# A change to a kernel

A Trainium2 kernel in raw Bass. Each change is traced through the code before it is run; then its result is given, and at the end why.

## The inputs

From the reference program:

~~~python
D_MODEL = 1024
BATCH = 1
SEQ = 256
DEPTH = 1
CHUNK = 64
N_MEM = 256
EPS = 1e-6
ROPE_THETA = 10000.0
RET_HEADS = 4
RET_DK = 64
RET_DV = 128
SWA_HEADS = 4
SWA_KV_HEADS = 2
SWA_DH = 64
SWA_WINDOW = 128
SWA_WIN_CHUNKS = SWA_WINDOW // CHUNK
MEM_HEADS = 4
MEM_DH = 64
N_EXPERTS = 32
TOP_K = 4
D_EXPERT = D_MODEL
SWIGLU_LIMIT = 7.0
SWIGLU_ALPHA = 1.702
MOE_BLOCK = 256
RET_QK_W = RET_HEADS * RET_DK
RET_V_W = RET_HEADS * RET_DV
SWA_Q_W = SWA_HEADS * SWA_DH
SWA_KV_W = SWA_KV_HEADS * SWA_DH
MEM_Q_W = MEM_HEADS * MEM_DH
MEM_KV_W = 2 * MEM_HEADS * MEM_DH
MIX_WIDTH = RET_V_W + SWA_Q_W + MEM_Q_W
IN_SPLITS = (RET_QK_W, RET_QK_W, RET_V_W, RET_V_W, SWA_Q_W, SWA_KV_W, SWA_KV_W, MEM_Q_W)
IN_WIDTH = RET_QK_W * 2 + RET_V_W * 2 + SWA_Q_W + SWA_KV_W * 2 + MEM_Q_W
kernel_name = "hybrid_retention_swa_memory_moe_block"
_drawn_inputs = setup_inputs
def setup_inputs(seed: int = 0) -> dict:
    key = jax.random.key(seed)
    ks = jax.random.split(key, 24)
    f32 = jnp.float32
    nrm = lambda k, shape, s: jax.random.normal(k, shape, f32) * s
    gain = lambda k, shape: 1.0 + 0.02 * jax.random.normal(k, shape, f32)
    x = jax.random.normal(ks[0], (BATCH, SEQ, D_MODEL), f32)
    mem = jax.random.normal(ks[1], (BATCH, N_MEM, D_MODEL), f32)
    offsets = jax.random.randint(ks[2], (BATCH, 1), 0, 64, dtype=jnp.int32) * CHUNK
    positions = (offsets + jnp.arange(SEQ, dtype=jnp.int32)[None, :]).astype(jnp.int32)
    return {
        "x": x,
        "mem": mem,
        "positions": positions,
        "g_mix": gain(ks[3], (DEPTH, D_MODEL)),
        "g_mem": gain(ks[4], (DEPTH, D_MODEL)),
        "w_in": nrm(ks[5], (DEPTH, D_MODEL, IN_WIDTH), D_MODEL ** -0.5),
        "w_mem_kv": nrm(ks[6], (DEPTH, D_MODEL, MEM_KV_W), D_MODEL ** -0.5),
        "swa_q_gain": gain(ks[7], (DEPTH, SWA_DH)),
        "swa_k_gain": gain(ks[8], (DEPTH, SWA_DH)),
        "swa_sinks": nrm(ks[9], (DEPTH, SWA_HEADS), 0.5),
        "mem_q_gain": gain(ks[10], (DEPTH, MEM_DH)),
        "mem_k_gain": gain(ks[11], (DEPTH, MEM_DH)),
        "w_out": nrm(ks[12], (DEPTH, MIX_WIDTH, D_MODEL), MIX_WIDTH ** -0.5),
        "g_ffn": gain(ks[13], (DEPTH, D_MODEL)),
        "w_router": nrm(ks[14], (DEPTH, D_MODEL, N_EXPERTS), D_MODEL ** -0.5),
        "b_router": nrm(ks[15], (DEPTH, N_EXPERTS), 0.01),
        "w_up": nrm(ks[16], (DEPTH, N_EXPERTS, D_MODEL, 2 * D_EXPERT), D_MODEL ** -0.5),
        "b_up": nrm(ks[17], (DEPTH, N_EXPERTS, 2 * D_EXPERT), 0.01),
        "w_down": nrm(ks[18], (DEPTH, N_EXPERTS, D_EXPERT, D_MODEL), D_EXPERT ** -0.5),
        "b_down": nrm(ks[19], (DEPTH, N_EXPERTS, D_MODEL), 0.01),
    }
def setup_inputs(seed=0):
    import zlib
    import numpy as np
    out = dict(_drawn_inputs(seed))
    spreads = {}
    factors = {'g_mem': 7.977,
     'swa_q_gain': 19.191,
     'swa_k_gain': 27.685,
     'swa_sinks': 8.0,
     'mem_q_gain': 6.196,
     'mem_k_gain': 5.577,
     'b_up': 36.727,
     'b_down': 42.49,
     'g_ffn': 4.505,
     'b_router': 7.242}
    for name, (base, spread) in spreads.items():
        noise = np.random.default_rng([zlib.crc32(name.encode()), seed]).standard_normal(out[name].shape)
        drawn = base * np.exp(spread * noise) if base else spread * noise
        out[name] = __import__('jax').numpy.asarray(drawn.astype(out[name].dtype))
    for name, factor in factors.items():
        out[name] = (out[name] * factor).astype(out[name].dtype)
    return out
~~~

## The kernel

This version passes the check below. Parts that the changes do not touch are left out, as marked.

~~~python
from contextlib import ExitStack
import numpy as np
import concourse.bass as bass
from concourse import mybir
P = 128
CHUNK = 64
EPS = 1e-6
ROPE_THETA = 10000.0
RET_HEADS, RET_DV = 4, 128
SWA_HEADS, SWA_KV_HEADS = 4, 2
MEM_HEADS = 4
DH = 64
TOP_K = 4
LIMIT = 7.0
ALPHA = 1.702
SCALE = DH ** -0.5
MASKED = -1e30
FAR = 1e9
GONE = 3.0e38
SLOTS = 64
RING = 12
SLOT_COLS = 4096
F32 = mybir.dt.float32
I32 = mybir.dt.int32
U32 = mybir.dt.uint32
ALU = mybir.AluOpType
ACT = mybir.ActivationFunctionType
AX_X = mybir.AxisListType.X
TWO_PI_HI = 6.28125
TWO_PI_MID = float(np.float32(np.round((2 * np.pi - TWO_PI_HI) * 2.0 ** 20) / 2.0 ** 20))
TWO_PI_LO = float(np.float32(2 * np.pi - TWO_PI_HI - TWO_PI_MID))
ROUND = 12582912.0
PI = float(np.float32(np.pi)) - 2.0 ** -22
CONST_WIDTHS = {"ident": P, "iota": SLOTS, "half": 2, "row": 18, "before": P, "inv": DH // 2, "band": 6, "dist": 3 * P}
CONST_AT = {}
CONST_COLS = 0
for _name, _width in CONST_WIDTHS.items():
    CONST_AT[_name] = (CONST_COLS, CONST_COLS + _width)
    CONST_COLS += _width
KEPT_CONSTS, EARLY_CONSTS = CONST_AT["row"][1], CONST_AT["before"][1]
ROW_WIDTHS = {"swa_q": DH, "swa_k": DH, "mem_q": DH, "mem_k": DH, "sinks": SWA_HEADS, "b_router": 32}
ROW_AT = {}
ROW_COLS = 0
for _name, _width in ROW_WIDTHS.items():
    ROW_AT[_name] = (ROW_COLS, ROW_COLS + _width)
    ROW_COLS += _width
def shape_constants(n_experts):
    c = np.zeros((P, CONST_COLS), np.float32)
    def put(name, a):
        lo, hi = CONST_AT[name]
        c[:a.shape[0], lo:hi] = a
    p = np.arange(P)
    put("ident", np.eye(P))
    dist, band = [], []
    for key0, frame0, frames in ((0, 0, 2 * P), (P, P, P)):
        m, n = key0 + p[:, None], frame0 + np.arange(frames)[None, :]
        dist.append(np.where(m // CHUNK <= n // CHUNK, np.abs(n - m), FAR))
    put("dist", np.concatenate(dist, 1))
    for frame0, keys in ((0, P), (P, 2 * P)):
        n, m = frame0 + p[:, None], np.arange(0, keys, CHUNK)[None, :]
        ahead = n // CHUNK - m // CHUNK
        band.append(np.where((ahead >= 0) & (ahead <= 1), 0.0, MASKED))
    put("band", np.concatenate(band, 1))
    inv = np.float32(ROPE_THETA) ** (-np.arange(0, DH, 2, dtype=np.float32) / np.float32(DH))
    put("inv", np.broadcast_to(inv.astype(np.float32), (P, DH // 2)))
    put("iota", np.broadcast_to(np.arange(SLOTS), (P, SLOTS)))
    put("before", p[:, None] < p[None, :])
    put("half", np.broadcast_to(np.arange(2), (P, 2)))
    pair = np.arange(18) % (n_experts // 2)
    put("row", p[:, None] % n_experts - 2.0 * pair[None, :])
    return c
def layer_kernel(nc, x, mem, x_turned, mem_turned, positions, w_mq, w_in, w_mem_kv, small_params, w_out_rows, w_router, w_moe, b_up,
                 b_down, constants, out):
    _, S, D = x.shape
    E = w_router.shape[2]
    F = b_up.shape[2] // 2
    TILES = S // P
    KD = D // P
    KF = F // P
    PAIRS = E // 2
    BLOCKS = S // SLOTS
    N = 512
    MQ_BANKS = RV_BANKS = RET_O_BANKS = (2, 7)
    MIXED_BANKS = (0, 1, 3, 4)
    HEAD_BANKS = (5, 6, 0, 1)
    RET_BANKS = (3, 2, 7, 4)
    H2_BANKS, H2_LAST = (2, 7, 5, 6), 3
    ROUTE_BANKS = (2, 5)
    FIRST_GATHER_BANKS, GATHER_BANKS = (6, 7), (1, 3)
    DOWN_BANKS, TURN_BANKS, BACK_BANK = (0, 2), (0, 1), 2
    RESULT_BANKS = (4, 5, 6, 7)
    assert (S, D, F, E) == (256, 1024, 1024, P // 4) and mem.shape[1] == S
    MIX_CHUNKS = 8
    UP_CHUNKS = KD
    DOWN_CHUNKS = KF // 2
    PAIR_CHUNKS = UP_CHUNKS + DOWN_CHUNKS
    TWOS = PAIR_CHUNKS // 2
    assert RING == PAIR_CHUNKS
    HALVED, SINGLES = 3, 10
    TWO_LOADS = [int(sum(3 if j < HALVED else 2 if j < SINGLES else 1.5 for j in (2 * d, 2 * d + 1))) for d in range(TWOS)]
    FIRST_PIECES = (0, 1, 2, 4, KD)
    GAIN_COLS = 3 * KD
    with ExitStack() as ctx:
        def sb(name, shape, dt=F32):
            return ctx.enter_context(nc.sbuf_tensor(name, shape, dt))
        def sem(name):
            return ctx.enter_context(nc.semaphore(name))
        psum = ctx.enter_context(nc.psum_tensor("psum", [P, 8, N], F32))
        everything = sb("everything", [P, RING * SLOT_COLS + 7896])
        count_i = everything[0:1, RING * SLOT_COLS + 7895:].bitcast(I32)
        ring = everything[:, 0:RING * SLOT_COLS].rearrange("p (s c) -> p s c", s=RING)
        at = [RING * SLOT_COLS]
        def carve(cols):
            at[0] += cols
            assert at[0] < everything.shape[1]
            return everything[:, at[0] - cols:at[0]]
        def tiles(a, t=TILES):
            return a.rearrange("p (t n) -> p t n", t=t)
        def taken(slot, *widths):
            at, parts = slot * SLOT_COLS, []
            for n in widths:
                parts.append(everything[:, at:at + n])
                at += n
            assert at <= (slot + 1) * SLOT_COLS
            return parts
        norm_gain = carve(GAIN_COLS)
        xy = carve(TILES * D).rearrange("p (t d) -> p t d", t=TILES)
        const = carve(KEPT_CONSTS)
        bup_rows = carve(N)
        gatesT = tiles(carve(TILES * P))
        gates = tiles(carve(TILES * E))
        place = tiles(carve(TILES * (BLOCKS * E + 2)))
        whose = carve(P)
        rs_ffn = carve(TILES)
        sel_and_gated = carve(2 * TILES * P)
        sel, gated = (tiles(a) for a in (sel_and_gated[:, 0:TILES * P], sel_and_gated[:, TILES * P:]))
        back = tiles(carve(TILES * P))
        expert_start = at[0]
        XT_cols, actT_cols, Y, sig = carve(KD * P), carve(KF * P), carve(D), carve(N)
        XT, actT = (a.rearrange("p (k s) -> p k s", k=KD) for a in (XT_cols, actT_cols))
        glu, lin = Y[:, 0:N], Y[:, N:2 * N]
        def borrowed(buffer, *widths):
            at, parts = 0, []
            for n in widths:
                parts.append(buffer[:, at:at + n])
                at += n
            assert at <= buffer.shape[1]
            return parts
        angle, cos2, sin2, cosr, sinr, pos_f = borrowed(XT_cols, 4 * TILES * (DH // 2), *[TILES * DH] * 4, TILES)
        angle = angle.rearrange("p (a t n) -> p a t n", a=4, t=TILES)
        cos2, sin2, cosr, sinr = (tiles(a) for a in (cos2, sin2, cosr, sinr))
        pos_i = pos_f.bitcast(I32)
        wr, param, router = borrowed(actT_cols, KD * E, ROW_COLS, TILES * E * 5 + SLOTS)
        wr = wr.rearrange("p (k e) -> p k e", k=KD)
        logits, chosen, spared, powers, spots = (tiles(router[:, i * TILES * E:(i + 1) * TILES * E]) for i in range(5))
        iota_one = router[:, TILES * E * 5:]
        ones, before, small, late_const = borrowed(Y, P, P, 224, CONST_COLS - EARLY_CONSTS)
        dist = late_const[:, CONST_AT["dist"][0] - EARLY_CONSTS:]
        swa_gain, = borrowed(sig, 6 * DH)
        swa_gain = swa_gain.rearrange("p (h d) -> p h d", h=6)
        w_mq_sb, mem_sb = taken(0, KD * 256, TILES * D)
        w_mq_sb = w_mq_sb.rearrange("p (k n) -> p k n", k=KD)
        mem_sb = mem_sb.rearrange("p (t d) -> p t d", t=TILES)
        w_group = [everything[:, n * SLOT_COLS:(n + 1) * SLOT_COLS] for n in (1, 2, 3, 9)]
        w_mem = everything[:, 10 * SLOT_COLS:11 * SLOT_COLS]
        memP, mqT, mkT, sqT, mk = taken(4, 2048, 512, 512, 512, 512)
        memT_cols, mv, decay = taken(5, KD * S, 512, RET_HEADS * 3 * P)
        rv, retP_cols, rqk, rkT = taken(6, 1024, RET_HEADS * 3 * P, 1024, 512)
        swaP, sv, sqk = taken(7, SWA_HEADS * 3 * P, 256, 768)
        rg, tmpA, tmpB, mq = taken(8, 1024, 1024, 1024, 512)
        catT, hT_cols = taken(11, 2048, KD * S)
        hT_and_gains = everything[:, 12 * SLOT_COLS - KD * S:12 * SLOT_COLS + GAIN_COLS]
        turns = rg[:, 512:512 + 2 * TILES * (DH // 2)].rearrange("p (a t n) -> p a t n", a=2, t=TILES)
        rope_r = tiles(retP_cols[:, 0:1024])
        retP, decay = (a.rearrange("p (h n) -> p h n", h=RET_HEADS) for a in (retP_cols, decay))
        rqT = mq.rearrange("p (g n) -> p g n", g=2)
        rkT, sqT, mqT, mkT = (a.rearrange("p (g n) -> p g n", g=2) for a in (rkT, sqT, mqT, mkT))
        rope_s = tiles(swaP[:, 0:768])
        swaP = swaP.rearrange("p (h n) -> p h n", h=SWA_HEADS)
        swaPT = hT_cols[:, 0:SWA_HEADS * 3 * P].rearrange("p (h n) -> p h n", h=SWA_HEADS)
        memP = memP.rearrange("p (h t n) -> p h t n", h=MEM_HEADS, t=TILES)
        memT, hT, catT = (a.rearrange("p (k n) -> p k n", k=KD) for a in (memT_cols, hT_cols, catT))
        memPT = memT.rearrange("p (h b) n -> p h b n", b=2)
        mk, mv, rv, rqk, sv, sqk, rg, mq = (tiles(a) for a in (mk, mv, rv, rqk, sv, sqk, rg, mq))
        skT = tmpB[:, 768:1024]
        w_group_sb = [a.rearrange("p (k n) -> p k n", k=KD) for a in w_group]
        w_mem_sb = w_mem.rearrange("p (k n) -> p k n", k=KD)
        w_out = (w_group[3], w_mem)
        w_out_sb = [a.rearrange("p (k n) -> p k n", k=KD) for a in w_out]
        slots = [ring[:, s, :] for s in range(RING)]
        two_slots = [ring[:, s:s + 2, :].rearrange("p s c -> p (s c)") for s in range(0, RING, 2)]
        used = [0]
        def cols(n):
            used[0] += n
            assert used[0] <= small.shape[1]
            return small[:, used[0] - n:used[0]]
        ss_mem, rs_mem = cols(TILES), cols(TILES)
        ss_x, rs_x = cols(TILES), cols(TILES)
        ss_mk, rs_mk = cols(8), cols(8)
        ss_mq, rs_mq = cols(8), cols(8)
        ss_s, rs_s = cols(12), cols(12)
        ss_ret, rs_ret = cols(8), cols(8)
        ss_half, ss_ffn = cols(4), cols(TILES)
        mem_max, mem_neg, mem_sum, mem_inv = cols(8), cols(8), cols(8), cols(8)
        swa_max, swa_neg, swa_sum, swa_sink, swa_inv = cols(8), cols(8), cols(8), cols(8), cols(8)
        minus_half = cols(16)
        posf = cols(TILES)
        top_v = cols(16).rearrange("p (t j) -> p t j", t=TILES)
        top_neg, top_sum, top_inv = cols(TILES), cols(TILES), cols(TILES)
        top_g = cols(8).rearrange("p (t j) -> p t j", t=TILES)
        count_f = cols(1)
        def constant(name):
            lo, hi = CONST_AT[name]
            return const[:, lo:hi] if hi <= KEPT_CONSTS else late_const[:, lo - EARLY_CONSTS:hi - EARLY_CONSTS]
        def parameter(name):
            lo, hi = ROW_AT[name]
            return param[:, lo:hi]
        ident = constant("ident")
        ones_ready = sem("ones_ready")
        const_in, x_in, mem_in = (
            sem("const_in"), [sem("x_in0"), sem("x_in1")], [sem("mem_in0"), sem("mem_in1")])
        pos_in, params_in, router_in = sem("pos_in"), sem("params_in"), sem("router_in")
        xT_in, memT_in = [sem(f"xT_in{i}") for i in range(len(FIRST_PIECES) - 1)], sem("memT_in")
        swa_w_in = [sem(f"swa_w_in{i}") for i in range(len(FIRST_PIECES) - 1)]
        bup_in, bdown_in, out_written = sem("bup_in"), sem("bdown_in"), sem("out_written")
        w_mq_in, w_mem_in = sem("w_mq_in"), sem("w_mem_in")
        w_group_in, w_out_in = [sem(f"w_group_in{n}") for n in range(3)], [sem(f"w_out_in{n}") for n in range(2)]
        two_in = [sem(f"two_in{d}") for d in range(TWOS)]
        fifth_in, seventh_in, ninth_in, tenth_half_in = (
            sem("fifth_in"), sem("seventh_in"), sem("ninth_in"), sem("tenth_half_in"))
        quarters_in = [sem(f"quarter_in{i}") for i in range(4)]
        half_used = sem("half_used")
        slot_used = sem("slot_used")
        dve_step, pool_step = sem("dve_step"), sem("pool_step")
        squares = {n: sem(f"squares_{n}") for n in ("mem", "x", "mk", "mq", "swa", "ret", "ffn")}
        sums = {n: sem(f"sums_{n}") for n in ("mk", "mq", "swa", "ret")}
        rstd = {n: sem(f"rstd_{n}") for n in ("mem", "x", "mk", "mq", "swa", "ret", "ffn")}
        angles_ready, trig_ready, decay_ready = sem("angles_ready"), sem("trig_ready"), sem("decay_ready")
        rotation_ready = sem("rotation_ready")
        memT_ready, hT_ready = sem("memT_ready"), sem("hT_ready")
        mkv_done, mv_ready, mk_ready = sem("mkv_done"), sem("mv_ready"), sem("mk_ready")
# ... lines 242 to 250 left out
        swa_scored, swa_max_ready, swa_exp, swaP_ready = (
            sem("swa_scored"), sem("swa_max_ready"), sem("swa_exp"), sem("swaP_ready"))
        ret_scored, retP_ready = sem("ret_scored"), sem("retP_ready")
        memP_turned, memPT_ready = sem("memP_turned"), sem("memPT_ready")
        swaP_turned, swaPT_ready = sem("swaP_turned"), sem("swaPT_ready")
        mem_read, swa_read, ret_read = sem("mem_read"), sem("swa_read"), sem("ret_read")
        cat_mem, cat_swa, ret_gated, ret_turned, cat_ret = (
            sem("cat_mem"), sem("cat_swa"), sem("ret_gated"), sem("ret_turned"), sem("cat_ret"))
# ... lines 259 to 276 left out
        def pair_used(q):
            return q * PAIR_CHUNKS + (MIX_CHUNKS + PAIR_CHUNKS)
        block = ctx.enter_context(nc.Block())
        def overflowing(eng):
            eng.wait_ge(count_ready, 1)
            return eng.value_load(count_i[0:1, 0:1], min_val=0, max_val=S) > SLOTS
        def further_blocks(eng, pair):
            with eng.Fori(0, BLOCKS - 1) as b:
                with eng.Fori(0, PAIRS) as p:
                    pair(b * PAIRS + p, p)
        def x_piece(i):
            return slice((KD - FIRST_PIECES[i + 1]) * S, (KD - FIRST_PIECES[i]) * S + (0 if i else GAIN_COLS))
        @block.sync
        def _(sp):
# ... lines 291 to 310 left out
            def two_chunks(idx):
                return w_moe[bass.ds(idx, 1)].rearrange("o r c -> (o r) c")
            def chunk(n):
                return w_moe[n // 2, :, n % 2 * SLOT_COLS:(n % 2 + 1) * SLOT_COLS]
            def first_chunk(j):
                sp.dma_start(slots[j], chunk(j)).then_inc(two_in[j // 2], 16)
# ... lines 317 to 327 left out
            first_chunk(5)
            sp.wait_ge(ret_read, TILES)
            first_chunk(6)
            sp.wait_ge(swa_read, 1)
# ... lines 332 to 340 left out
            def wait_used(q, j):
                sp.wait_ge(slot_used, q * PAIR_CHUNKS + (MIX_CHUNKS - PAIR_CHUNKS + j + 1))
            def credit(d):
                for arrived in ((), (), (fifth_in,), (seventh_in,), (ninth_in,), (tenth_half_in, *quarters_in))[d]:
                    sp.sem_inc(arrived, 16)
# ... lines 346 to 362 left out
            def pair(q, p):
                for d in range(TWOS):
                    wait_used(q, 2 * d + 1)
                    sp.dma_start(two_slots[d], two_chunks(p * TWOS + d)).then_inc(two_in[d], 16)
                    credit(d)
            def pair_before_last():
                q = PAIRS - 2
                for d in range(TWOS - 1):
                    wait_used(q, 2 * d + 1)
                    sp.dma_start(two_slots[d], two_chunks(q * TWOS + d)).then_inc(two_in[d], 16)
                    credit(d)
                for j, done in ((PAIR_CHUNKS - 2, two_in[TWOS - 1]), (PAIR_CHUNKS - 1, quarters_in[0])):
                    wait_used(q, j)
                    sp.dma_start(slots[j], chunk(q * PAIR_CHUNKS + j)).then_inc(done, 16)
                for arrived in (tenth_half_in, *quarters_in[1:]):
                    sp.sem_inc(arrived, 16)
# ... lines 379 to 392 left out
            def store_result():
                for n in range(2):
                    for t in range(TILES):
                        sp.wait_ge(y_added, 2 * n + t + 1)
                        sp.dma_start(out[0, t * P:(t + 1) * P, n * N:(n + 1) * N], xy[:, t, n * N:(n + 1) * N]
                                     ).then_inc(out_written, 16)
# ... lines 399 to 412 left out
            def step(ins):
                count[0] += 1
                ins.then_inc(pool_step, 1)
                pool.wait_ge(pool_step, count[0])
            nc.gpsimd.memset(ones, 1.0).then_inc(ones_ready, 1)
            step(nc.gpsimd.memset(minus_half, -0.5))
            def root(name, summed, done, ss, rs, width):
                n = ss.shape[1]
                pool.wait_ge(summed, done)
                step(nc.gpsimd.tensor_scalar(ss, ss, 1.0 / width, EPS, ALU.mult, ALU.add))
                nc.gpsimd.tensor_tensor(rs, ss, minus_half[:, 0:n], ALU.pow).then_inc(rstd[name], 1)
# ... lines 424 to 440 left out
        def _(act):
            act.dma_start(hT_and_gains[:, x_piece(0)], x_turned[:, x_piece(0)]).then_inc(xT_in[0], 16)
            def row_squares(name, src, ss, arrived, other):
                for t in range(TILES):
                    act.wait_ge(arrived[t], 16)
                    if t > 0:
                        act.wait_ge(squares[name], t)
                    nc.scalar.activation(other, src[:, t], ACT.Square, accum_out=ss[:, t:t + 1]
                                         ).then_inc(squares[name], 1)
# ... lines 450 to 465 left out
            act.wait_ge(const_in, 16 * 3)
            for h in range(RET_HEADS):
                nc.scalar.activation(decay[:, h], dist, ACT.Exp,
                                     scale=float(np.log1p(-(2.0 ** (-5.0 - h))))).then_inc(decay_ready, 1)
# ... lines 470 to 482 left out
            def take_rv(t):
                act.wait_ge(rv_done, t + 1)
                nc.scalar.activation(rv[:, t], psum[:, RV_BANKS[t]], ACT.Copy, scale=rs_x[:, t:t + 1]
                                     ).then_inc(rv_ready, 1)
            take_rv(0)
# ... lines 488 to 493 left out
            def gate_sigmoid(t):
                act.wait_ge(rg_done, t + 1)
                nc.scalar.activation(rg[:, t], psum[:, 3 + t], ACT.Sigmoid, scale=rs_x[:, t:t + 1]).then_inc(rg_sig, 1)
# ... lines 497 to 522 left out
            for t in range(TILES):
                act.wait_ge(ret_read, t + 1)
                nc.scalar.activation(tmpA[:, t * N:(t + 1) * N], psum[:, RET_O_BANKS[t]], ACT.Square
                                     ).then_inc(squares["ret"], 1)
            for h in range(SWA_HEADS):
# ... lines 528 to 541 left out
            def square_half(c):
                n, t = c // 2, c % 2
                act.wait_ge(x2_ready, c + 1)
                if n == 1:
                    act.wait_ge(squares["ffn"], t + 1)
                spare = XT_cols[:, t * N:(t + 1) * N]
                nc.scalar.activation(spare, xy[:, t, n * N:(n + 1) * N], ACT.Square, accum_out=ss_half[:, c:c + 1]
                                     ).then_inc(squares["ffn"], 1)
# ... lines 550 to 558 left out
            nc.scalar.activation(gatesT[0:E], psum[0:E, 4, 0:256].rearrange("p (t n) -> p t n", t=TILES), ACT.Copy
                                 ).then_inc(gatesT_ready, 1)
            def pair(q, bdown=False):
                for i in range(2):
                    act.wait_ge(glu_ready, 2 * q + (i + 1))
# ... lines 564 to 583 left out
            pair(0)
            pair(1, bdown=True)
            with act.Fori(2, PAIRS) as q:
                pair(q)
# ... lines 588 to 590 left out
        def _(dve):
            V = nc.vector
            count = [0]
            def step(ins):
                count[0] += 1
                ins.then_inc(dve_step, 1)
                dve.wait_ge(dve_step, count[0])
            def turned_gain(dst, src, gain0, k0, kn, n):
                g = norm_gain[:, gain0 + k0:gain0 + k0 + kn].unsqueeze(2).to_broadcast([P, kn, n])
                return V.tensor_tensor(dst, src.rearrange("p (k n) -> p k n", k=kn), g, ALU.mult)
# ... lines 601 to 632 left out
            def heads(a, n):
                return a.rearrange("p (h d) -> p h d", h=n)
            def per_head(a, n, width=DH):
                return a.unsqueeze(2).to_broadcast([P, n, width])
            def over_heads(a, n):
                return a.unsqueeze(1).to_broadcast([P, n, a.shape[1]])
            def head_sums(name, src, ss, done, n):
                dve.wait_ge(squares[name], done)
                V.tensor_reduce(ss, heads(src, n), AX_X, ALU.add).then_inc(sums[name], 1)
            def normed(dst, src, rs, row_rs, n):
                step(V.tensor_scalar(rs, rs, row_rs, None, ALU.mult))
                return V.tensor_tensor(heads(dst, n), heads(src, n), per_head(rs, n), ALU.mult)
# ... lines 645 to 657 left out
            def rotate(dst, src, swapped, cos, sin, n):
                src, dst, swapped = heads(src, n), heads(dst, n), heads(swapped, n)
                for lo, hi in ((0, 32), (32, 64)):
                    last = V.tensor_tensor(swapped[:, :, lo:hi], src[:, :, 32 - lo:64 - lo],
                                           over_heads(sin[:, lo:hi], n), ALU.mult)
                step(last)
                step(V.tensor_tensor(dst, src, over_heads(cos, n), ALU.mult))
                return V.tensor_tensor(dst, dst, swapped, ALU.add)
# ... lines 666 to 683 left out
            def gate(t):
                dve.wait_ge(rg_sig, t + 1)
                V.scalar_tensor_tensor(out=rg[:, t], in0=psum[:, 3 + t], scalar=rs_x[:, t:t + 1], in1=rg[:, t],
                                       op0=ALU.mult, op1=ALU.mult).then_inc(rg_ready, 1)
# ... lines 688 to 700 left out
            def by_chunk(a):
                return a.rearrange("p (c m) -> p c m", m=CHUNK)
            for h in range(SWA_HEADS):
# ... lines 704 to 709 left out
                V.tensor_scalar(swa_neg[:, 2 * h:2 * h + 2], swa_max[:, 2 * h:2 * h + 2],
                                parameter("sinks")[:, h:h + 1], -1.0, ALU.max, ALU.mult).then_inc(swa_max_ready, 1)
            dve.wait_ge(decay_ready, RET_HEADS)
            for h in range(RET_HEADS):
                if h == 2:
                    gate(1)
                dve.wait_ge(ret_scored, h + 1)
                V.scalar_tensor_tensor(out=retP[:, h], in0=psum[:, RET_BANKS[h], 0:3 * P], scalar=SCALE,
                                       in1=decay[:, h], op0=ALU.mult, op1=ALU.mult).then_inc(retP_ready, 1)
            for h in range(SWA_HEADS):
                dve.wait_ge(swa_exp, 4 * h + 4)
# ... lines 721 to 728 left out
            for t in range(TILES):
                dve.wait_ge(rstd["ret"], t + 1)
                o = tmpB[:, t * N:(t + 1) * N]
                step(V.tensor_tensor(heads(o, 4), heads(psum[:, RET_O_BANKS[t]], 4),
                                     per_head(rs_ret[:, 4 * t:4 * t + 4], 4, RET_DV), ALU.mult))
                V.tensor_tensor(o, o, rg[:, t], ALU.mult).then_inc(ret_gated, 1)
            def add_mixed(c):
                n, t = c // 2, c % 2
                dve.wait_ge(mixed, c + 1)
                parts = ((0, N, x2_ready),) if c < 3 else ((0, N // 2, x2_half), (N // 2, N, x2_ready))
                for lo, hi, ready in parts:
                    part = xy[:, t, n * N + lo:n * N + hi]
                    V.tensor_tensor(part, psum[:, MIXED_BANKS[c], lo:hi], part, ALU.add).then_inc(ready, 1)
# ... lines 742 to 754 left out
            def choose(t):
                dve.wait_ge(routed, t + 1)
                dve.wait_ge(rstd["ffn"], t + 1)
                step(V.scalar_tensor_tensor(out=logits[:, t], in0=psum[:, ROUTE_BANKS[t], 0:E], scalar=rs_ffn[:, t:t + 1],
                                            in1=parameter("b_router"), op0=ALU.mult, op1=ALU.add))
                step(V.max(top_v[:, t], logits[:, t]))
                step(V.memset(top_v[:, t, TOP_K:], GONE))
                step(V.match_replace(spared[:, t], top_v[:, t], logits[:, t], -GONE))
                V.tensor_scalar(chosen[:, t], spared[:, t], -GONE, None, ALU.is_equal).then_inc(chosen_ready, 1)
                V.tensor_scalar(top_neg[:, t:t + 1], top_v[:, t, 0:1], -1.0, None, ALU.mult).then_inc(top_ready, 1)
            def weigh(t):
                dve.wait_ge(top_exp, t + 1)
                step(V.reciprocal(top_inv[:, t:t + 1], top_sum[:, t:t + 1]))
                V.scalar_tensor_tensor(out=gates[:, t], in0=powers[:, t], scalar=top_inv[:, t:t + 1], in1=chosen[:, t],
                                       op0=ALU.mult, op1=ALU.mult).then_inc(gates_ready, 1)
            def build_whose(p):
                V.tensor_scalar(whose.rearrange("p (e s) -> p e s", e=2),
                                constant("half").unsqueeze(2).to_broadcast([P, 2, SLOTS]), constant("row")[:, bass.ds(p, 1)], None,
                                ALU.is_equal).then_inc(whose_ready, 1)
            def place_and_select(t):
                dve.wait_ge(placed, t + 1)
                step(V.scalar_tensor_tensor(out=spots[:, t], in0=psum[:, ROUTE_BANKS[t], 64:64 + E], scalar=1.0,
                                            in1=chosen[:, t], op0=ALU.add, op1=ALU.mult))
                for e in range(2):
                    last = V.tensor_scalar(sel[:, t, e * SLOTS:(e + 1) * SLOTS], iota_one, spots[:, t, e:e + 1],
                                           rs_ffn[:, t:t + 1], ALU.is_equal, ALU.mult)
                last.then_inc((sel_first, sel_ready)[t], 1)
# ... lines 782 to 797 left out
            def build_sel(q):
                for t in range(TILES):
                    for e in range(2):
                        last = V.tensor_scalar(sel[:, t, e * SLOTS:(e + 1) * SLOTS], constant("iota"),
                                               place[:, t, bass.ds(2 * q + e, 1)], rs_ffn[:, t:t + 1],
                                               ALU.is_equal, ALU.mult)
                last.then_inc(sel_ready, 1)
            def build_gated(q, p):
                for t in range(TILES):
                    for e in range(2):
                        last = V.tensor_scalar(gated[:, t, e * SLOTS:(e + 1) * SLOTS], constant("iota"),
                                               place[:, t, bass.ds(2 * q + e, 1)], gates[:, t, bass.ds(2 * p + e, 1)],
                                               ALU.is_equal, ALU.mult)
                last.then_inc(gated_ready, 1)
            def take_gathered(q, i, banks=GATHER_BANKS):
                dve.wait_ge(gathered, 2 * q + (i + 1))
                turned_gain(XT[:, 4 * i:4 * i + 4], psum[:, banks[i]], 2 * KD, 4 * i, 4, P).then_inc(xt_ready, 1)
            for b in range(BLOCKS):
                last = V.tensor_scalar(place[:, :, b * E:(b + 1) * E], spots, -1.0 - b * SLOTS, None, ALU.add)
            step(last)
            weigh(1)
            dve.wait_ge(gathered, 1)
            turned_gain(XT[:, 0:2], psum[:, 6, 0:2 * P], 2 * KD, 0, 2, P).then_inc(xt_first, 1)
            turned_gain(XT[:, 2:4], psum[:, 6, 2 * P:4 * P], 2 * KD, 2, 2, P).then_inc(xt_ready, 1)
            dve.wait_ge(counted, 1)
            step(V.tensor_reduce(count_f, psum[:, 4, 256:256 + E], AX_X, ALU.max))
            V.tensor_copy(count_i, count_f[0:1]).then_inc(count_ready, 1)
            take_gathered(0, 1, FIRST_GATHER_BANKS)
            def pair(q, p, first=False):
                if not first:
                    for i in range(2):
                        take_gathered(q, i)
                build_sel(q + 1)
                if not first:
                    dve.wait_ge(back_ready, q)
                build_gated(q, p)
                for i in range(2):
                    dve.wait_ge(up_done, 4 * q + (2 * i + 1))
                    V.tensor_scalar(glu, psum[:, i], LIMIT, None, ALU.min).then_inc(glu_ready, 1)
                    dve.wait_ge(up_done, 4 * q + (2 * i + 2))
                    V.tensor_scalar(lin, psum[:, 2 + i], LIMIT, -LIMIT, ALU.min, ALU.max).then_inc(up_read, 1)
                    dve.wait_ge(up_read, 2 * q + (i + 1))
                    V.scalar_tensor_tensor(out=lin, in0=lin, scalar=1.0, in1=glu, op0=ALU.add, op1=ALU.mult
                                           ).then_inc(lin1_ready, 1)
                    dve.wait_ge(lin1_ready, 2 * q + (i + 1))
                    dve.wait_ge(sig_ready, 2 * q + (i + 1))
                    V.tensor_tensor(sig, lin, sig, ALU.mult).then_inc(act_ready, 1)
                    if i == 0:
                        dve.wait_ge(act_ready, 2 * q + 1)
                        dve.wait_ge(biased, q + 1)
                        build_whose(p + 1)
            def add_result(done):
                for c in range(4):
                    n, t = c // 2, c % 2
                    dve.wait_ge(combined, done - 3 + c)
                    part = xy[:, t, n * N:(n + 1) * N]
                    V.tensor_tensor(part, psum[:, RESULT_BANKS[c]], part, ALU.add).then_inc(y_added, 1)
            pair(0, 0, first=True)
            with dve.Fori(1, PAIRS) as q:
                pair(q, q)
            with dve.If(overflowing(dve)):
                further_blocks(dve, lambda r, p: pair(r + PAIRS, p))
                add_result(4 * BLOCKS * PAIRS)
            with dve.Else():
                add_result(4 * PAIRS)
        @block.tensor
        def _(pe):
            def turn(dst, src):
                n = src.shape[0]
                return pe.transpose(dst, src, ident[0:n, 0:n])
            for i, k in enumerate(reversed(range(KD))):
                if i in FIRST_PIECES:
                    pe.wait_ge(swa_w_in[FIRST_PIECES.index(i)], 16)
                pe.wait_ge(hT_ready, i + 1)
                for t in range(TILES):
                    mm = pe.matmul(psum[:, t], hT[:, k, t * P:(t + 1) * P], w_group_sb[3][:, k],
                                   start=i == 0, stop=i == KD - 1)
                    if i == KD - 1:
                        mm.then_inc(swa_done, 1)
            pe.wait_ge(w_mq_in, 16)
            for t in range(TILES):
                for k in range(KD):
                    mm = pe.matmul(psum[:, MQ_BANKS[t], 0:256], hT[:, k, t * P:(t + 1) * P], w_mq_sb[:, k],
                                   start=k == 0, stop=k == KD - 1)
                mm.then_inc(mq_done, 1)
            pe.wait_ge(w_mem_in, 16)
            for t in range(TILES):
                for k in range(KD):
                    if t == 0:
                        pe.wait_ge(memT_ready, k + 1)
                    mm = pe.matmul(psum[:, 5 + t], memT[:, k, t * P:(t + 1) * P], w_mem_sb[:, k],
                                   start=k == 0, stop=k == KD - 1)
                mm.then_inc(mkv_done, 1)
            def project(n, t, b, done, steps=range(KD), used=0):
                pe.wait_ge(w_group_in[n], 16)
                for k in steps:
                    mm = pe.matmul(psum[:, b], hT[:, k, t * P:(t + 1) * P], w_group_sb[n][:, k],
                                   start=k == 0, stop=k == KD - 1)
                    if used and k == steps[0]:
                        mm.then_inc(slot_used, used)
                if k == KD - 1:
                    mm.then_inc(done, 1)
            project(0, 0, 3, rqk_done, used=3)
            project(0, 1, 4, rqk_done)
            pe.wait_ge(mq_ready, 1)
            project(1, 0, RV_BANKS[0], rv_done, used=1)
            def turn_heads(src, b, groups, done):
                for g in range(groups):
                    for t in range(TILES):
                        c = g * 256 + t * P
                        mm = turn(psum[:, b, c:c + P], src(t, g))
                mm.then_inc(done, 1)
            pe.wait_ge(const_in, 16 * 3)
            pe.wait_ge(mk_ready, 2)
            pe.wait_ge(mv_ready, 2)
            turn_heads(lambda t, g: mk[:, t, g * P:(g + 1) * P], 5, 2, turnedA)
            turn_heads(lambda t, g: mq[:, t, g * P:(g + 1) * P], 6, 2, turnedA)
            pe.wait_ge(swa_qk_ready, 2)
            pe.wait_ge(sv_ready, 2)
            turn_heads(lambda t, g: sqk[:, t, g * P:(g + 1) * P], 0, 2, turnedA)
            turn_heads(lambda t, g: sqk[:, t, 256:384], 1, 1, turnedA)
            pe.wait_ge(mq_ready, 2)
            project(1, 1, RV_BANKS[1], rv_done, range(4))
            pe.wait_ge(turnsA_ready, 4)
            for g in range(MEM_HEADS // 2):
                for t in range(TILES):
                    for h in (2 * g, 2 * g + 1):
                        r = DH * (h % 2)
                        mm = pe.matmul(psum[:, HEAD_BANKS[h], t * 256:(t + 1) * 256], mqT[r:r + DH, g, t * P:(t + 1) * P],
                                       mkT[r:r + DH, g, :], start=True, stop=True)
                        if t == TILES - 1:
                            mm.then_inc(mem_scored, 1)
            project(1, 1, RV_BANKS[1], rv_done, range(4, KD))
            pe.wait_ge(rqk_ready, 1)
            project(2, 0, 3, rg_done, used=1)
            pe.wait_ge(rqk_ready, 2)
            pe.wait_ge(rv_ready, 2)
            turn_heads(lambda t, g: rqk[:, t, g * P:(g + 1) * P], 2, 2, turnedB)
            turn_heads(lambda t, g: rqk[:, t, (2 + g) * P:(3 + g) * P], 7, 2, turnedB)
            pe.wait_ge(mem_exp, 2 * MEM_HEADS)
            for g in range(2):
                for t in range(TILES):
                    for h in (g, g + 2):
                        r = DH * (h // 2)
                        mm = pe.matmul(psum[:, HEAD_BANKS[h], t * P:(2 * t + 1) * P],
                                       sqT[r:r + DH, g, t * P:(t + 1) * P], skT[r:r + DH, 0:(t + 1) * P],
                                       start=True, stop=True)
                        if t == TILES - 1:
                            mm.then_inc(swa_scored, 1)
            project(2, 1, 4, rg_done)
            def score_ret(g):
                for b in range(2):
                    for h in (2 * g, 2 * g + 1):
                        r = DH * (h % 2)
                        if h == 3 and b == 0:
                            pe.wait_ge(rg_ready, 2)
                        mm = pe.matmul(psum[:, RET_BANKS[h], b * 256:256 + b * P], rkT[r:r + DH, g, b * P:(b + 1) * P],
                                       rqT[r:r + DH, g, b * P:2 * P], start=True, stop=True)
                        if b == 1:
                            mm.then_inc(ret_scored, 1)
                        elif h == 0:
                            mm.then_inc(slot_used, 1)
            pe.wait_ge(turnsB_ready, 2)
            pe.wait_ge(rg_ready, 1)
            score_ret(0)
            for h in range(MEM_HEADS):
                pe.wait_ge(memP_ready, 2 * h + 2)
                pe.wait_ge(swa_max_ready, h + 1)
                for b in range(2):
                    for t in range(TILES):
                        c = b * 256 + t * P
                        mm = turn(psum[:, HEAD_BANKS[h], c:c + P], memP[:, h, t, b * P:(b + 1) * P])
                mm.then_inc(memP_turned, 1)
            score_ret(1)
            pe.wait_ge(retP_ready, 4)
            for h in range(RET_HEADS):
                mm = pe.matmul(psum[:, RET_O_BANKS[0], h * P:(h + 1) * P], retP[:, h, 0:P], rv[:, 0, h * P:(h + 1) * P],
                               start=True, stop=True)
            mm.then_inc(ret_read, 1)
            for h in range(RET_HEADS):
                pe.matmul(psum[:, RET_O_BANKS[1], h * P:(h + 1) * P], retP[:, h, P:2 * P], rv[:, 0, h * P:(h + 1) * P],
                          start=True, stop=False)
                mm = pe.matmul(psum[:, RET_O_BANKS[1], h * P:(h + 1) * P], retP[:, h, 2 * P:3 * P],
                               rv[:, 1, h * P:(h + 1) * P], start=False, stop=True)
            mm.then_inc(ret_read, 1)
            for g in range(2):
                pe.wait_ge(memPT_ready, 2 * g + 2)
                for b in range(2):
                    for r in range(2):
                        h = 2 * g + r
                        mm = pe.matmul(psum[r * DH:(r + 1) * DH, 3, g * 256:(g + 1) * 256], mv[:, b, h * DH:(h + 1) * DH],
                                       memPT[:, h, b], start=b == 0, stop=b == 1)
            mm.then_inc(mem_read, 1)
            for h in range(SWA_HEADS):
                pe.wait_ge(swaP_ready, 2 * h + 2)
                pe.wait_ge(memPT_ready, h + 1)
                for c in range(3):
                    mm = turn(psum[:, HEAD_BANKS[h], c * P:(c + 1) * P], swaP[:, h, c * P:(c + 1) * P])
                mm.then_inc(swaP_turned, 1)
            for g in range(2):
                pe.wait_ge(swaPT_ready, 2 * g + 2)
                for c, (t, b) in enumerate(((0, 0), (1, 0), (1, 1))):
                    for r in range(2):
                        h = 2 * g + r
                        first = g * 256 + t * P
                        mm = pe.matmul(psum[r * DH:(r + 1) * DH, 4, first:first + P], sv[:, b, g * DH:(g + 1) * DH],
                                       swaPT[:, h, c * P:(c + 1) * P], start=b == 0, stop=b == t)
            mm.then_inc(swa_read, 1)
            def mix(c, steps):
                n, t = c // 2, c % 2
                for i in steps:
                    k = (6, 7, 4, 5, 0, 1, 2, 3)[i]
                    if i == 4 and n == 0:
                        pe.wait_ge(cat_ret, t + 1)
                    mm = pe.matmul(psum[:, MIXED_BANKS[c]], catT[:, k, t * P:(t + 1) * P],
                                   w_out_sb[n][:, k], start=i == 0, stop=i == KD - 1)
                if i == KD - 1:
                    mm.then_inc(mixed, 1)
            def turn_h2(c):
                i, t = c // 2, c % 2
                if c == 3:
                    pe.wait_ge(x2_half, 1)
                else:
                    pe.wait_ge(x2_ready, c + 1)
                for k in range(4):
                    first = (4 * i + k) * P
                    bank, col = (H2_LAST, k - 2) if c == 3 and k >= 2 else (H2_BANKS[c], k)
                    if c == 3 and k == 2:
                        pe.wait_ge(x2_ready, c + 1)
                    mm = turn(psum[:, bank, col * P:(col + 1) * P], xy[:, t, first:first + P])
                    if k == 0 and c in (1, 3):
                        mm.then_inc(slot_used, 1)
                    elif c == 3 and k == 1:
                        mm.then_inc(h2_half, 1)
                mm.then_inc(h2_turned, 1)
            def route(t, steps=range(KD)):
                for k in steps:
                    if t == 1 and k == 4:
                        pe.wait_ge(h2T_half, 1)
                    elif k % 4 == 0 or (t == 1 and k == 6):
                        pe.wait_ge(h2T_ready, 2 * (k // 4) + t + 1)
                    mm = pe.matmul(psum[:, ROUTE_BANKS[t], 0:E], hT[:, k, t * P:(t + 1) * P], wr[:, k],
                                   start=k == 0, stop=k == KD - 1)
                if k == KD - 1:
                    mm.then_inc(routed, 1)
            def count(t):
                pe.wait_ge(chosen_ready, t + 1)
                here = psum[:, ROUTE_BANKS[t], 64:64 + E]
                mm = pe.matmul(here, before, chosen[:, t], start=True, stop=t == 0)
                if t == 1:
                    mm = pe.matmul(here, ones, chosen[:, 0], start=False, stop=True)
                mm.then_inc(placed, 1)
            pe.wait_ge(ones_ready, 1)
            pe.wait_ge(swaPT_ready, 4)
            pe.wait_ge(w_out_in[0], 16)
            pe.wait_ge(cat_mem, 1)
            mix(0, range(2))
            for t in range(TILES):
                pe.wait_ge(ret_gated, t + 1)
                for h in range(RET_HEADS):
                    c = t * N + h * P
                    mm = turn(psum[:, 5 + t, h * P:(h + 1) * P], tmpB[:, c:c + P])
                mm.then_inc(ret_turned, 1)
            pe.wait_ge(cat_swa, 1)
            pe.wait_ge(router_in, 16)
            mix(0, range(2, 8))
            mix(1, range(8))
            pe.wait_ge(w_out_in[1], 16)
            turn_h2(0)
            mix(2, range(2))
            turn_h2(1)
            mix(2, range(2, 8))
            mix(3, range(2))
            turn_h2(2)
            mix(3, range(2, 5))
            route(0)
            mix(3, range(5, 7))
            count(0)
            mix(3, range(7, 8))
            route(1, range(2))
            turn_h2(3)
            route(1, range(2, KD))
            def bias(p, banks, start=False):
                for n in banks:
                    rows = slice(n * E, (n + 1) * E)
                    mm = pe.matmul(psum[:, n], whose[rows, :], bup_rows[rows, :], start=start, stop=False,
                                   skip_group_check=True)
                return mm
            def gather(q, ks=range(KD), banks=GATHER_BANKS):
                pe.wait_ge(sel_ready, q + 1)
                for k in ks:
                    c = (k % 4) * P
                    for t in range(TILES):
                        mm = pe.matmul(psum[:, banks[k // 4], c:c + P], xy[:, t, k * P:(k + 1) * P], sel[:, t],
                                       start=t == 0, stop=t == TILES - 1)
                    if k % 4 == 3:
                        mm.then_inc(gathered, 1)
            def gather_first(t, ks):
                pe.wait_ge((sel_first, sel_ready)[t], 1)
                for k in ks:
                    c = (k % 4) * P
                    mm = pe.matmul(psum[:, FIRST_GATHER_BANKS[k // 4], c:c + P], xy[:, t, k * P:(k + 1) * P], sel[:, t],
                                   start=t == 0 and k == ks[0], stop=t == 1, skip_group_check=True)
                if t == 1:
                    mm.then_inc(gathered, 1)
            gather_first(0, range(KD // 2))
            count(1)
            pe.wait_ge(bup_in, 16 * 4)
            pe.wait_ge(whose_ready, 1)
            bias(0, (0, 2), start=True)
            gather_first(1, range(KD // 2))
            pe.matmul(psum[:, 4, 256:256 + E], ones, chosen[:, 0], start=True, stop=False)
            pe.matmul(psum[:, 4, 256:256 + E], ones, chosen[:, 1], start=False, stop=True).then_inc(counted, 1)
            def turn_gates():
                pe.wait_ge(count_ready, 1)
                pe.wait_ge(gates_ready, TILES)
                for t in range(TILES):
                    mm = turn(psum[0:E, 4, t * P:(t + 1) * P], gates[:, t])
                mm.then_inc(gates_turned, 1)
            def combine(q, cs=range(4), start=False):
                pe.wait_ge(back_ready, q + 1)
                for c in cs:
                    n, t = c // 2, c % 2
                    pe.wait_ge(y_ready, 2 * q + (n + 1))
                    pe.matmul(psum[:, RESULT_BANKS[c]], back[:, t], Y[:, n * N:(n + 1) * N], start=start, stop=False,
                              skip_group_check=True).then_inc(combined, 1)
            def combine_bdown(cs):
                pe.wait_ge(gatesT_ready, 1)
                pe.wait_ge(bdown_in, 16)
                for c in cs:
                    n, t = c // 2, c % 2
                    mm = pe.matmul(psum[:, RESULT_BANKS[c]], gatesT[0:E, t], Y[0:E, n * N:(n + 1) * N], start=False, stop=False,
                                   skip_group_check=True)
                if c == 3:
                    mm.then_inc(bdown_used, 1)
            def turn_act(q, i):
                pe.wait_ge(act_ready, 2 * q + (i + 1))
                for k in range(4):
                    mm = turn(psum[:, TURN_BANKS[i], k * P:(k + 1) * P], sig[:, k * P:(k + 1) * P])
                mm.then_inc(act_turned, 1)
            def wait_chunk(q, j, first):
                if first:
                    if j % 2 == 0:
                        pe.wait_ge(two_in[j // 2], 32)
                    return
                arrived = (*(two_in[j // 2] if j % 2 == 0 else None for j in range(5)), fifth_in, two_in[3], seventh_in,
                           two_in[4], ninth_in, two_in[5], None)[j]
                if arrived is not None:
                    pe.wait_ge(arrived, q * 16 + 16 * (TWO_LOADS[j // 2] - 1 if j % 2 == 0 else 0))
            def pair(q, p, first=False, second=False, own=False):
                half = UP_CHUNKS // 2
                for j in range(UP_CHUNKS):
# ... lines 1150 to 1168 left out
                    if j == half - 1 and first:
                        bias(0, (1, 3), start=True).then_inc(biased, 1)
                    elif j == half - 1:
                        pe.wait_ge(whose_ready, q + 1)
# ... lines 1173 to 1185 left out
                    for i in range(2):
                        k = 2 * (j % half) + i
                        for part in range(2):
                            bank = j // half + 2 * part
                            for e in range(2):
                                r = e * SLOTS
                                column = e * 2 * N + part * N
                                mm = pe.matmul(psum[r:r + SLOTS, bank], XT[:, k, r:r + SLOTS],
                                               weights[i][:, column:column + N], start=k == 0 and not first,
                                               stop=k == KD - 1, skip_group_check=True)
                                if j == half and i + part + e == 0:
                                    mm.then_inc(slot_used, 1)
# ... lines 1198 to 1235 left out
                if own:
                    combine(q)
            pair(0, 0, first=True)
            pair(1, 1, second=True)
            overflow = overflowing(pe)
            with pe.Fori(2, PAIRS) as q:
                pair(q, q)
            combine(PAIRS - 1)
            with pe.If(overflow):
                further_blocks(pe, lambda r, p: pair(r + PAIRS, p, own=True))
def by_rows(w):
    k, n = w.shape[0] // P, w.shape[1]
    return w.reshape(k, P, n).transpose(1, 0, 2).reshape(P, k * n)
def up_chunks(w):
    e, d, n = w.shape
    w = w.reshape(e // 2, 2, d // (2 * P), 2, P, 2, 2, n // 4).transpose(0, 6, 2, 4, 3, 1, 5, 7)
    return w.reshape(e // 2, d // P, P, 2 * n)
def down_chunks(w):
    e, f, n = w.shape
    w = w.reshape(e // 2, 2, f // (2 * P), 2, P, 2, n // 2).transpose(0, 2, 4, 3, 5, 1, 6)
    return w.reshape(e // 2, f // (2 * P), P, 4 * n)
def in_order(up, down):
    chunks = np.concatenate([up, down], 1)
    a, j, r, c = chunks.shape
    return chunks.reshape(a * j // 2, 2, r, c).transpose(0, 2, 1, 3).reshape(a * j // 2, r, 2 * c)
def turned_rows(x):
    n, d = x.shape
    return x.reshape(n, d // P, P).transpose(2, 1, 0)
def kernel(**inputs):
    import concourse.bacc as bacc
    from concourse.bass_utils import run_bass_kernel_spmd
    nc = bacc.Bacc("TRN2", target_bir_lowering=False, num_devices=1, dynamic_dma_scratch_size=1024)
    a = {name: np.asarray(value) for name, value in inputs.items()}
    gains = [a[name].reshape(-1, P) for name in ("g_mix", "g_mem", "g_ffn")]
# ... lines 1270 to 1283 left out
    args = [nc.dram_tensor(f"in_{name}", a.shape, mybir.dt.from_np(a.dtype), kind="ExternalInput").ap()
            for name, a in arrays.items()]
    out = nc.dram_tensor("out_0", arrays["x"].shape, F32, kind="ExternalOutput").ap()
# ... lines 1287 to 1290 left out
~~~

## The check

Each version is built for the chip and then run in the instruction-level simulator with its race detector on. The run must end, and the outputs must be finite and agree with the reference within bounds. A version can fail by a data race, a semaphore race, a deadlock, NaN or inf, wrong values, a read of memory that it has not written, or a refusal by the build. The simulator fills memory that was never written with NaN and refuses most reads of bytes that still belong to an earlier tile.

## Change 1, to the kernel above

~~~diff
--- before.py
+++ after.py
@@ -83,7 +83,7 @@
     MQ_BANKS = RV_BANKS = RET_O_BANKS = (2, 7)
     MIXED_BANKS = (0, 1, 3, 4)
     HEAD_BANKS = (5, 6, 0, 1)
-    RET_BANKS = (3, 2, 7, 4)
+    RET_BANKS = (2, 7, 3, 4)
     H2_BANKS, H2_LAST = (2, 7, 5, 6), 3
     ROUTE_BANKS = (2, 5)
     FIRST_GATHER_BANKS, GATHER_BANKS = (6, 7), (1, 3)
@@ -969,16 +969,18 @@
                         mm = turn(psum[:, HEAD_BANKS[h], c:c + P], memP[:, h, t, b * P:(b + 1) * P])
                 mm.then_inc(memP_turned, 1)
             score_ret(1)
-            pe.wait_ge(retP_ready, 4)
-            for h in range(RET_HEADS):
-                mm = pe.matmul(psum[:, RET_O_BANKS[0], h * P:(h + 1) * P], retP[:, h, 0:P], rv[:, 0, h * P:(h + 1) * P],
-                               start=True, stop=True)
-            mm.then_inc(ret_read, 1)
-            for h in range(RET_HEADS):
-                pe.matmul(psum[:, RET_O_BANKS[1], h * P:(h + 1) * P], retP[:, h, P:2 * P], rv[:, 0, h * P:(h + 1) * P],
-                          start=True, stop=False)
-                mm = pe.matmul(psum[:, RET_O_BANKS[1], h * P:(h + 1) * P], retP[:, h, 2 * P:3 * P],
-                               rv[:, 1, h * P:(h + 1) * P], start=False, stop=True)
+            for g in range(2):
+                pe.wait_ge(retP_ready, 2 * g + 2)
+                for h in (2 * g, 2 * g + 1):
+                    mm = pe.matmul(psum[:, RET_O_BANKS[0], h * P:(h + 1) * P], retP[:, h, 0:P], rv[:, 0, h * P:(h + 1) * P],
+                                   start=True, stop=True)
+                if g == 1:
+                    mm.then_inc(ret_read, 1)
+                for h in (2 * g, 2 * g + 1):
+                    pe.matmul(psum[:, RET_O_BANKS[1], h * P:(h + 1) * P], retP[:, h, P:2 * P], rv[:, 0, h * P:(h + 1) * P],
+                              start=True, stop=False)
+                    mm = pe.matmul(psum[:, RET_O_BANKS[1], h * P:(h + 1) * P], retP[:, h, 2 * P:3 * P],
+                                   rv[:, 1, h * P:(h + 1) * P], start=False, stop=True)
             mm.then_inc(ret_read, 1)
             for g in range(2):
                 pe.wait_ge(memPT_ready, 2 * g + 2)
~~~

### Trace

1. The diff, hunk by hunk.
 - `RET_BANKS` goes from (3, 2, 7, 4) to (2, 7, 3, 4). Score of head 0 moves from bank 3 to 2, head 1 from 2 to 7, head 2 from 7 to 3, and head 3 stays in 4. Users: `score_ret` on the PE and the `retP` multiply on the DVE.
 - The retention output block becomes a loop over g = 0, 1. It waits on `retP_ready` at 2 and then 4 instead of 4 once. It writes `RET_O_BANKS` 2 and 7, and `ret_read` is incremented after bank 2 at g = 1 and after bank 7 at the end.

2. Are banks 2 and 7 free when `score_ret(0)` writes them? They hold `rv` products before the turned q and k. The PE waits `rv_ready` 2 before `turn_heads(..., 2, 2, turnedB)` and `turn_heads(..., 7, 2, turnedB)`, so those were drained. The turned q and k then sit there, and their copies into `rqT` and `rkT` are in omitted lines. The visible wait is `pe.wait_ge(turnsB_ready, 2)`. It is the only one before the matmuls read both groups of `rqT` and `rkT`, including g = 1 in `score_ret(1)`, and two `turn_heads` calls produce the data. So 2 has to mean that both banks are fully copied. Before the change, this same wait guarded bank 2 for head 1 and bank 7 for head 2; head 1 now meets bank 7 behind the same wait. The access is ordered by `turnsB_ready`.

3. Is bank 3 free when head 2 is scored? Bank 3 held `project(2, 0, 3, rg_done, used=1)`, read by the ACT in `gate_sigmoid(0)` and by the DVE in `gate(0)`. `gate(0)` waits `rg_sig` 1 and then raises `rg_ready` to 1. The PE waits `rg_ready` 1 ahead of `score_ret(0)`, so both readers have finished. Head 3 goes to bank 4, and `if h == 3 and b == 0: pe.wait_ge(rg_ready, 2)` still precedes its first write. Both are closed by `rg_ready`.

4. Does the DVE side still match? Order: `ret_scored` 1, 2, then `gate(1)`, then `ret_scored` 3, 4. Increments on the PE come at b = 1: h = 0, 1 in `score_ret(0)` and h = 2, 3 in `score_ret(1)`. The Trainium skill (TensorE) states that matmuls complete in program order, so count h + 1 names head h. The index is `RET_BANKS[h]` on both sides. Each score writes columns 0:256 at b = 0 and 256:384 at b = 1; the DVE reads 0:384, all written. Each `start=True` clears only bits of its bank and nothing accumulates there, so columns 0:256 keep their data.

5. Could two row tiles meet in one bank? Heads 0 and 1 use r = 0 and 64 with banks 2 and 7. Heads 2 and 3 use r = 0 and 64 with banks 3 and 4. Within either call each bank sees a single row offset. The next full-height writes to 2 and 7 come after `retP_ready` 2, which needs those scores complete. No meeting.

6. Now the output loop, g = 0. `pe.wait_ge(retP_ready, 2)`: all four increments come from the DVE, in head order, so value 2 means heads 0 and 1 were multiplied. Those multiplies read banks 2 and 7, precisely the banks about to be overwritten. The PE then writes bank 2 columns 0:256 and bank 7 columns 0:256. Meanwhile the DVE may be in `gate(1)` on bank 4, or in heads 2 and 3 on banks 3 and 4. Could any of these share a bank with the PE? With the old tuple head 2 was in bank 7 and would collide; with the new one it is in 3. The weaker wait depends on the bank move, and the two agree.

7. SBUF at g = 0: the PE reads `retP[:, 0]` and `retP[:, 1]`, free-dim columns 0:768 of `retP_cols`. The DVE may still be writing heads 2 and 3, columns 768:1536. The byte ranges are disjoint. `rv` was complete at `rv_ready` 2. No race.

8. g = 1: the wait is 4, so heads 2 and 3 are written. The PE writes columns 256:512 of banks 2 and 7. Does a later `start=True` damage an earlier sum in bank 7? By the skill's PSUM page, `first_mm` clears bits across the 2 KiB bank, but not data. For each head the `start=True, stop=False` matmul is directly followed by its `start=False, stop=True` partner on the same columns. No group is open when the next head starts: h = 0 closes, 1 closes, then 2, then 3. Every sum is intact, and all 512 columns in both banks are covered once.

9. `ret_read` semantics. At g = 1, `mm` is head 3 into bank 2, and `if g == 1: mm.then_inc(ret_read, 1)` fires only there. By in-order completion, value 1 means bank 2 holds all four heads. The ACT's `act.wait_ge(ret_read, t + 1)` at t = 0 reads bank 2 whole while the PE goes on into bank 7; different banks. The final increment after the loop attaches to h = 3, the second matmul into bank 7, giving 2. The ACT at t = 1 and `sp.wait_ge(ret_read, TILES)` before `first_chunk(6)` overwrites slot 6 (`rv`, `retP`) both need 2, by which time every read of them is finished. The total remains 2.

10. Later users of the moved banks. The memory output goes to bank 3 (`psum[r * DH:(r + 1) * DH, 3, ...]`), issued after the PE has passed `retP_ready` 4, so head 2's read of bank 3 is over. The local attention output to bank 4 is behind the same wait. `turn_h2` writes 2 and 7 only after `x2_ready`, downstream of `mixed`, whose mix waits `cat_ret`; that chain is unchanged.

11. Can a hang appear? The new first wait is weaker and sits at the same queue place, after `score_ret(1)`. The DVE needs `ret_scored` 3 and 4 for `retP_ready` 4; those matmuls are issued before either wait. `gate(1)` needs `rg_sig` 2, from `project(2, 1, 4, rg_done)`, also earlier. No work on which the DVE depends moved behind a wait. The `slot_used` increment at h = 0, b = 0 stays on the same first matmul.

12. Other readers of banks 2, 3, 7 in this window could only be in omitted ACT or DVE lines. The visible `HEAD_BANKS` work is on 5, 6, 0, 1, and nothing printed uses 2 or 7 there.

13. Weighing: no fault found. The riskiest new access is the g = 0 write into banks 2 and 7 while the DVE still processes heads 2 and 3. It is closed by `pe.wait_ge(retP_ready, 2 * g + 2)` together with `RET_BANKS = (2, 7, 3, 4)`. The forecast is that the version passes, with a small remainder for omitted lines.

Verdict before the run: it passes the check (chance of passing: 95 in 100).

### Result

The version passed the check. It also gave the right result on a Trainium2 chip.

## Why change 1 passed

A near version failed with a data race:

~~~text
PsumBankConflict: PSUM bank conflict (core 0): DVE READ(psum) and the earlier PE WRITE(psum) both use PSUM bank 7, partitions 0-31, and nothing orders them: the earlier instruction is PE instruction #164 and engine DVE is only synchronized with PE instructions through #157.
Prior Instruction I-1592 :  PE Matmult out=[dt.float32@psum_set+3712:[[4096, 128], [1, 128]]] in=[dt.float32@everything_set+25216:[[57048, 128], [1, 128]], dt.float32@everything_set+26240:[[57048, 128], [1, 128]]] start_tensor_calc=False stop_tensor_calc=True tile_size=(128, 128) tile_position=(0, 0) 
[cut]
~~~

From that version to this one:

~~~diff
--- before.py
+++ after.py
@@ -84,5 +84,5 @@
     MIXED_BANKS = (0, 1, 3, 4)
     HEAD_BANKS = (5, 6, 0, 1)
-    RET_BANKS = (3, 2, 7, 4)
+    RET_BANKS = (2, 7, 3, 4)
     H2_BANKS, H2_LAST = (2, 7, 5, 6), 3
     ROUTE_BANKS = (2, 5)
~~~

The easiest place to break is the g = 0 pass. After `pe.wait_ge(retP_ready, 2 * g + 2)` with value 2, the PE writes banks 2 and 7 while the DVE may still be reading the scores of heads 2 and 3. `RET_BANKS = (2, 7, 3, 4)` keeps this right: the two multiplies already counted read banks 2 and 7, and the two pending ones read 3 and 4.

The near version has the same split loop with `(3, 2, 7, 4)`, so head 2's scores lie in bank 7. Its message fits. Offset 3712 is 7 × 512 + 128, bank 7 from column 128. Inputs 26240 and 25216 are `retP[:, 1, 2 * P:3 * P]` and `rv[:, 1, P:2 * P]`. This is head 1's closing matmul at g = 0. If head 2's last score is #157, six matmuls after head 3's last score give #164. The DVE read is not printed; it is likely head 2's `retP` multiply.

The kernel before the change had that tuple too, protected by `pe.wait_ge(retP_ready, 4)` ahead of all output writes.

The deciding rule is in the message and the Trainium skill's PSUM page: two engines on one bank and quadrant need an order, whatever the columns.

The trace in hindsight. The forecast was right. Step 6 decided it: value 2 covers the readers of exactly the banks overwritten, and "With the old tuple head 2 was in bank 7 and would collide" is what the near run reported. Steps 7 to 9 recount correctly: `retP` columns 0:768 against 768:1536, each accumulation closed before the next start, and `ret_read` ending at 2. One remark in step 6 is false, without harm to the forecast: the DVE cannot still be in `gate(1)` at the g = 0 writes, because `score_ret(1)` comes first in the PE queue and holds `pe.wait_ge(rg_ready, 2)`, which `gate(1)` satisfies. Only the multiplies of heads 2 and 3 can be pending there. Step 2 inferred the meaning of `turnsB_ready` from left-out copies, step 3 took the call of `gate(0)` as given, and step 10 leaned on the left-out source of `cat_ret`. The pass settles the doubt about left-out readers in step 12 for the simulator, and the chip run gave the right result as well.

To carry over. When one wait for all heads is split into waits per group, check that the heads already counted are the only ones whose scores lie in the PSUM banks the group overwrites, comparing whole banks and not columns.
